# A change to a kernel

A Trainium2 kernel in raw Bass. Each change is traced through the code before it is run; then its result is given, and at the end why.

## The inputs

From the reference program:

~~~python
D_MODEL = 1024
BATCH = 1
SEQ = 512
DEPTH = 1
N_MIXERS = 2
N_ATTN_LAYERS = (DEPTH + N_MIXERS - 1) // N_MIXERS
N_FOURIER_LAYERS = DEPTH // N_MIXERS
N_DIFF_HEADS = 8
DIFF_HEAD_DIM = D_MODEL // N_DIFF_HEADS // 2
DIFF_V_DIM = 2 * DIFF_HEAD_DIM
Q_BLOCK = 128
N_FOURIER_GROUPS = 4
FOURIER_GROUP_DIM = D_MODEL // N_FOURIER_GROUPS
N_EXPERT_GROUPS = 4
EXPERTS_PER_GROUP = 4
N_EXPERTS = N_EXPERT_GROUPS * EXPERTS_PER_GROUP
EXPERT_TOP_K = 2
D_EXPERT = D_MODEL // 2
N_ADA = 6
ADA_INIT_SCALE = 0.5
EPS = 1e-6
DEPTH_2 = 2
N_ATTN_HEADS = 8
HEAD_DIM = D_MODEL // 16
ATTN_DIM = N_ATTN_HEADS * HEAD_DIM
FORGET_BIAS_MEAN = 3.0
POOL_WINDOWS = (2, 4, 8, 16)
N_POOL_GROUPS = len(POOL_WINDOWS)
POOL_GROUP_DIM = D_MODEL // 8
POOL_DIM = N_POOL_GROUPS * POOL_GROUP_DIM
EVEN_IN_DIM = 3 * ATTN_DIM + N_ATTN_HEADS + POOL_DIM
EVEN_MIX_DIM = ATTN_DIM + POOL_DIM
CONV_DIM = D_MODEL
CONV_WIDTH = 31
D_FF = 2816
FFN_CONV_WIDTH = 3
N_EVEN = (DEPTH_2 + 1) // 2
def setup_inputs(seed=0):
    out = dict(first_inputs(seed))
    for name, value in second_inputs(seed + 1).items():
        if name != "x":
            out[name + "_2"] = value
    return out
def setup_inputs(seed=0):
    import zlib
    import numpy as np
    out = dict(_drawn_inputs(seed))
    spreads = {}
    factors = {'norm_mix': 5.969,
     'norm_ffn': 4.306,
     'attn_lam_q1': 200.0,
     'attn_lam_k1': 53.16,
     'attn_lam_q2': 8.0,
     'attn_lam_k2': 8.0,
     'attn_subln': 6.316,
     'router_group_b': 8.0,
     'router_expert_b': 8.0,
     'even_q_norm_g_2': 6.118,
     'even_k_norm_g_2': 4.964,
     'odd_dw_b_2': 3.254,
     'odd_ln_b_2': 6.627,
     'ffn_conv_b_2': 3.172}
    for name, (base, spread) in spreads.items():
        noise = np.random.default_rng([zlib.crc32(name.encode()), seed]).standard_normal(out[name].shape)
        drawn = base * np.exp(spread * noise) if base else spread * noise
        out[name] = __import__('jax').numpy.asarray(drawn.astype(out[name].dtype))
    for name, factor in factors.items():
        out[name] = (out[name] * factor).astype(out[name].dtype)
    return out
~~~

## The kernel

This version passes the check below. Parts that the changes do not touch are left out, as marked.

~~~python
from contextlib import ExitStack
import concourse.bass as bass
from concourse import mybir
F32 = mybir.dt.float32
F32R = mybir.dt.float32r
I32 = mybir.dt.int32
U32 = mybir.dt.uint32
ALU = mybir.AluOpType
ACT = mybir.ActivationFunctionType
AX = mybir.AxisListType
P = 128
T = 512
NT = T // P
D = 1024
KC = D // P
H = 8
DH = 64
NE = 16
# ... lines 19 to 28 left out
PARTS_M = 6
# ... lines 30 to 41 left out
LAST_FIRST = [KC - 1, KC - 2] + list(range(KC - 2))
# ... lines 43 to 74 left out
CONST = Cols([("eps", 1), ("eps2", 1), ("one", 1), ("pick", NT * P), ("ident", P), ("upto", P), ("before", P), ("dist", 2 * T - P), ("causal", P),
# ... lines 76 to 82 left out
class Stream:
    def __init__(self, sem, name, src, raw, hi, lo, loaded=None, before=0):
        self.src, self.raw, self.hi, self.lo = src, raw, hi, lo
        self.loaded = [sem(f"{name}_loaded{s}") for s in range(SLOTS)] if loaded is None else loaded
        self.before = before
# ... lines 88 to 90 left out
    def load(self, sp, i, c, src_i=None):
        s = c % SLOTS
        j = i if src_i is None else src_i
# ... lines 94 to 101 left out
    def split_lo(self, dve, i, c):
        s = c % SLOTS
        dve.wait_ge(self.hi_done, i * SLOTS + (c + 1))
        dve.tensor_tensor(self.lo[:, s, :], self.raw[:, s, :], self.hi[:, s, :].bitcast(F32),
                          ALU.subtract).then_inc(self.lo_done, 1)
# ... lines 107 to 125 left out
        loaded, before = self.loaded[c % RING]
# ... lines 127 to 129 left out
    def split_lo(self, dve, base, c):
        dve.wait_ge(self.hi_done, base + (c + 1))
        dve.tensor_tensor(self.lo[c % PARTS_M], self.ring[:, c % RING], self.hi[c % PARTS_M].bitcast(F32),
                          ALU.subtract).then_inc(self.lo_done, 1)
# ... lines 134 to 139 left out
def build(nc, a, out):
    ctx = ExitStack()
    with ctx:
# ... lines 143 to 244 left out
        with ExitStack() as st:
# ... lines 246 to 250 left out
            y_tok = sb("y_tok", [P, 2, NT, D], stack=st)
# ... lines 252 to 295 left out
        ps = ctx.enter_context(nc.psum_tensor("ps", [P, 8, T], F32))
# ... lines 297 to 320 left out
        def C(name, i=0, w=None):
            s = CONST[name]
            return const[:, s] if w is None else const[:, s.start + i:s.start + i + w]
        def PR(name, i=0, w=None):
            s = PARAM[name]
            return param[:, s] if w is None else param[:, s.start + i:s.start + i + w]
# ... lines 327 to 338 left out
        sm = ExpertStream(sem, a["w_m"], ring, [w_hi[:, s] for s in range(SLOTS)] + [m_hi[:, s] for s in range(PARTS_M - SLOTS)],
                          [w_lo[:, s] for s in range(SLOTS)] + [m_lo[:, s] for s in range(PARTS_M - SLOTS)],
                          [(loaded, 16 * A_GROUPS) for loaded in sa.loaded] + [(in_x, 16), (in_const, 16),
                           (in_x1, 16), (in_param, 48)] + [(landed, 16) for landed in in_ada[SLOTS:]])
        ones_done, cond_done = sems("ones_done cond_done")
        ada_step, mod_done, rb_copied = sems("ada_step mod_done rb_copied")
        late_done = sem("late_done")
        x_new, sq_done, sq_free = sems("x_new sq_done sq_free")
        std_done, rstd_done, rms_step, rb_done = sems("std_done rstd_done rms_step rb_done")
        t_done, hhi_done, hlo_done = sems("t_done hhi_done hlo_done")
        acc_free, v_mm, v_out = sems("acc_free v_mm v_out")
        lam_step, lam_mm, lam_e = sems("lam_step lam_mm lam_e")
        hd_ready, s_ready, s_free, nm_ready, exp_ready = sems("hd_ready s_ready s_free nm_ready exp_ready")
        r_ready, c_ready, a_ready = sems("r_ready c_ready a_ready")
        tr_ready, pt_ready, o_ready, o_copied, o_squared = sems("tr_ready pt_ready o_ready o_copied o_squared")
        o_std_done, o_r_done, o_scaled, o_tr = sems("o_std_done o_r_done o_scaled o_tr")
        h_turned, h_tok_done, shift_done, h_stored, router_mm = sems("h_turned h_tok_done shift_done h_stored router_mm")
        wr_step, bias_mm, gain_diag_done, shift_in, std_split = sems("wr_step bias_mm gain_diag_done shift_in std_split")
        route, route_sel, route_exp, rounds_done = sems("route route_sel route_exp rounds_done")
        onehot_done, slots_done, slot_idx, iota_done, idx_ready = sems("onehot_done slots_done slot_idx iota_done idx_ready")
        first_turned, first_hi, first_lo = lam_mm, bias_mm, wr_step
        rows_known, std_hi_done, row_parts = route, shift_in, gain_diag_done
        ROW_STEPS = 5
        e_turned, e_hi_done, e_lo_done = sems("e_turned e_hi_done e_lo_done")
        silu_done, hid_done, hid_turned, hid_hi_done, hid_lo_done = sems(
# ... lines 364 to 370 stand in the diff
        wf_hi_done, f_mm, f_copied = lam_e, v_mm, cond_done
        wf_done = sem("wf_done")
        f_step, f_exp = sems("f_step f_exp")
        negc_done, glu_zero = ones_done, rb_copied
        sel_done = sem("sel_done")
        c_stored, c_spread = in_c, y_loaded
        win_step, mix_step, mixed_done, pool_mm = sems("win_step mix_step mixed_done pool_mm")
        g_ck, g_nck, g_s, g_free, g_nm, g_exp, g_r, g_p = sems(
            "g_ck g_nck g_s g_free g_nm g_exp g_r g_p")
        g_tr, g_pt, g_o, g_hi, g_lo = sems("g_tr g_pt g_o g_hi g_lo")
        tap0, tap1, conv_done, silu2, gv_done, ghi_done, glo_done, down_done = sems(
            "tap0 tap1 conv_done silu2 gv_done ghi_done glo_done down_done")
        z_done, r_kept_done = sems("z_done r_kept_done")
        pe_taps = sem("pe_taps")
        taps_in, blocks_done = w2_in, sel_done
        m_spread, d_squared, m_rows, d_new = g_tr, g_pt, g_nm, g_exp
        shifted_in = [sem(f"shifted_in{p}") for p in range(2)]
        sig_done, glu_done, dve_tap, prod_done, part_step, part_done, centred, ln_silu = sems(
            "sig_done glu_done dve_tap prod_done part_step part_done centred ln_silu")
        def shifted_rows(p, g, first, sets):
            n = SHIFTS * (sets - 1) + T
            rows = glu[32 * g:32 * (g + 1), p, first:first + n]
# ... lines 393 to 395 left out
        def _(sp):
# ... lines 397 to 435 left out
            for c in range(8):
                sm.load(sp, 0, 0, c)
            for t in range(NT):
                store_tokens(t)
            for c in range(8, RING):
                sm.load(sp, 0, 0, c)
            sp.wait_ge(rounds_done, 1)
            n_rounds = sp.value_load(rounds[0:1, 0:1], min_val=1, max_val=NT)
            with sp.Fori(1, n_rounds * NE) as n:
                e = n & (NE - 1)
                sp.lower_val(e)
                for c in range(RING):
                    sm.load(sp, n * 12, e, c)
            sp.wait_ge(y_free, n_rounds * NE)
            for t in range(NT):
                for choice in range(2):
                    row = choice * T + t * P
                    sp.dma_start(y_tok[:, choice, t], y_dram[row:row + P]).then_inc(y_loaded[t], 16)
# ... lines 454 to 496 left out
            for n, m in enumerate(LAST_FIRST):
# ... lines 498 to 501 left out
        def _(act):
            norm = [0]
            def rms_square(n, j, k, ready=None, src=x, sem=x_new):
                if j == 0:
                    sqrt_table()
                if ready is not None:
# ... lines 508 to 510 left out
            def squares_of_both(ready):
                for j, k in enumerate(LAST_FIRST):
# ... lines 513 to 523 left out
            def split_and_square(stream, i, c0, blocks, n, ready, done=0, behind=None, gain=None):
                for c in range(KC + 1):
                    if done <= c < blocks:
                        stream.split_hi(act, i, c0 + c + AHEAD)
                    if c:
                        if gain is not None:
                            gained_hi(c - 1, gain, ready)
                        rms_square(n, c - 1, c - 1, ready)
                    if behind is not None and c in behind:
                        behind[c]()
            def rms_std(n):
                act.wait_ge(sq_free, 4 + KC * (n + 1))
                act.activation(std, ps[:, sum_bank(n), 0:P], ACT.Sqrt, bias=C("eps"), scale=1.0 / D).then_inc(std_done, 1)
            def hi_parts(at, bias=None, after={}):
                for k in range(KC):
                    act.wait_ge(t_done, at + k + 1)
                    if bias is None:
# ... lines 541 to 564 left out
            def stage_bias(h):
                if h >= 2:
                    act.wait_ge(s_free, NT * (h - 1))
                act.activation(hd_bias[:, h % 2], C("dist"), ACT.Copy, scale=C("slope", h, 1)).then_inc(hd_ready, 1)
# ... lines 569 to 605 left out
            def root_of_o(h0, h1):
                act.wait_ge(o_squared, NT * h1)
                act.activation(o_std[:, :, h0:h1], o_ssq[:, :, h0:h1], ACT.Sqrt, bias=C("eps"), scale=1.0 / P)\
# ... lines 609 to 650 left out
            def gain_diagonals():
                act.wait_ge(mod_done, KC + 1)
                for k in range(KC):
                    act.activation(gain_diag[k], C("ident"), ACT.Copy, scale=scale2[:, k:k + 1]).then_inc(gain_diag_done, 1)
            def shift_by_chunks():
# ... lines 656 to 658 left out
                act.activation(e_hi[:], by_chunks, ACT.Copy).then_inc(shift_done, 1)
                act.activation(shift_rows[:].rearrange("q (k p) -> q k p", k=KC), by_chunks, ACT.Copy, scale=shift_lo_row)\
                   .then_inc(shift_done, 1)
# ... lines 662 to 666 left out
            act.sem_inc(std_split, NT)
            act.activation(scrap[:, 1:2], ones[:, 0:1], ACT.Exp)
            act.sem_inc(silu_done, 1)
            act.sem_inc(y_evicted, 1)
            act.wait_ge(rstd_done, 2)
            for t in range(NT):
# ... lines 673 to 675 left out
                if t < 2:
                    act.wait_ge(route_sel, t + 1)
                    act.activation((r44[:, 1], r4[:, 9])[t], (r44[:, 0], r4[:, 8])[t], ACT.Exp).then_inc(route_exp, 1)
            act.wait_ge(rounds_done, 1)
            n_rounds = act.value_load(rounds[0:1, 0:1], min_val=1, max_val=NT)
# ... lines 681 to 683 left out
            def gate_silu(base, c, n):
                sm.multiplied(act, base, c)
                act.wait_ge(hid_done, n + 1)
                act.activation(e_silu[:], ps[:, 2], ACT.Silu).then_inc(silu_done, 1)
            def hidden_hi(n, dst=None):
                act.wait_ge(hid_turned, n + 2)
                act.activation((hid_hi[:] if dst is None else dst).rearrange("p f c -> p (f c)"), ps[:, 4], ACT.Copy)\
                   .then_inc(hid_hi_done, 1)
            def evict_y(base, c, n, s, bank=5):
                sm.multiplied(act, base, c)
                act.wait_ge(y_free, n + 1)
                act.activation(e_y[s][:].rearrange("p (b c) -> p b c", b=2), ps[:, bank:bank + 2], ACT.Copy).then_inc(y_evicted, 1)
            def expert_act(r, e, s):
# ... lines 697 to 699 left out
                for c in range(8, 20):
                    if not last or c + AHEAD_M < 24:
                        sm.split_hi(act, base, lap, c + AHEAD_M)
                    if c == 12:
                        hidden_hi(n - 1)
                    if c == 13:
                        gate_silu(base, 11, n)
                    if c == 16 and not last:
                        expert_tokens_hi(n + 1)
                    if c == 18 and last:
                        hidden_hi(n, e_hi[:, 0:FEC])
                evict_y(base, 19, n - 1, 1 - s)
                if last:
                    act.wait_ge(y_evicted, n + 1)
                    act.activation(late_hi[0], e_y[0][:], ACT.Copy).then_inc(late_hi_done, 1)
            with act.Fori(0, n_rounds) as r:
                base, lap = r * (12 * NE), r * NE
                act.wait_ge(late_hi_done, r + NT)
                for c in range(AHEAD_M):
                    sm.split_hi(act, base, lap, c)
                    if c == 1:
                        act.wait_ge(first_turned, r + 2)
                        act.activation(e0_hi[:, 0:KC // 2].rearrange("p k c -> p (k c)"), ps[:, FIRST], ACT.Copy).then_inc(first_hi, 1)
                act.wait_ge(e_turned, r * NE + 3)
                act.activation(e0_hi[:, KC // 2:].rearrange("p k c -> p (k c)"), ps[:, FIRST + 1], ACT.Copy).then_inc(e_hi_done, 1)
                for c in range(8):
# ... lines 726 to 731 stand in the diff
                    expert_act(r, m * 2 + 2, 0)
                expert_act(r, NE - 1, 1)
                evict_y(base, 12 * NE - 1, r * NE + (NE - 1), 1, 0)
            act.wait_ge(y_evicted, n_rounds * NE + 1)
            act.activation(late_hi[1], e_y[1][:], ACT.Copy).then_inc(late_hi_done, 1)
            sqrt_table()
            sb_.split_hi(act, 0, 0)
            squares_of_both(KC)
            act.wait_ge(rms_step, 2)
            act.activation(std, rms_t[:, 0], ACT.Sqrt, bias=C("eps2"), scale=1.0 / D).then_inc(std_done, 1)
            act.activation(rms_t[:, 1], ps[:, SSQ, 0:P], ACT.Sqrt, bias=C("eps"), scale=1.0 / D).then_inc(std_done, 1)
            act.sem_inc(sq_done, KC)
            act.wait_ge(w2_in, 32)
            act.activation(wf_hi[:], w_f[:], ACT.Copy).then_inc(wf_hi_done, 1)
            sb_.split_hi(act, 0, 1)
            hi_parts(2 * KC, after={2: 2, 5: 3})
            for c in range(Q2, Q2 + 3):
                sb_.split_hi(act, 0, c)
            act.wait_ge(f_mm, V_MM + 1)
            act.activation(negc[0:H], ps[0:H, 4], ACT.Copy).then_inc(f_copied, 1)
            sb_.multiplied(act, 0, SLOTS - 1)
            for t in range(NT):
# ... lines 754 to 761 left out
            def ln_qk(i, key):
                act.wait_ge(b_ms, 2 * i + key + 1)
                bank = SSQ if i else 2 + key
                act.activation(sq2[:, key], ps[:, bank], ACT.Ln, bias=C("eps")).then_inc(b_ln, 1)
# ... lines 766 to 875 left out
            rms_squares(5, ready=4 * KC, order=LAST_FIRST)
# ... lines 877 to 920 left out
            act.activation(std, d_var, ACT.Sqrt, bias=C("eps")).then_inc(std_done, 1)
# ... lines 922 to 930 left out
        def _(pe):
            def rms_sum(n, k, src=None):
                pe.wait_ge(sq_done, KC * n + k + 1)
                sum_of(tmp[:, k % 4] if src is None else src[:, k], 0, k == 0, k == KC - 1, bank=sum_bank(n))
            def sum_of(sq, at, first, end, by=None, bank=SSQ, free=True):
                for t in range(NT):
                    last = pe.matmul(ps[32 * t:32 * (t + 1), bank, at:at + P], ones[:, 0:32] if by is None else by, sq[:, t * P:(t + 1) * P],
                                     start=first, stop=end, skip_group_check=True, tile_position=(0, 32 * t))
# ... lines 939 to 947 left out
            def spread(rows, bank, done=rb_done):
                for t in range(NT):
                    last = pe.matmul(ps[:, bank, t * P:(t + 1) * P], C("pick", t * P, P), rows, start=True, stop=True,
                                     skip_group_check=True)
                last.then_inc(done, 1)
            def unread(n, bank=2):
                for _ in range(n):
                    pe.matmul(ps[:, bank], C("ident"), const[:, 0:T], start=True, stop=True, skip_group_check=True)
# ... lines 956 to 966 left out
            def product(dst, w, k, first, last, src_hi=None, src_lo=None):
                hi, lo = w
                a_hi = h_hi[:, k] if src_hi is None else src_hi
                a_lo = h_lo[:, k] if src_lo is None else src_lo
                pe.matmul(dst, hi, a_hi, start=first, stop=False, skip_group_check=True)
                pe.matmul(dst, hi, a_lo, start=False, stop=False, skip_group_check=True)
                return pe.matmul(dst, lo, a_hi, start=False, stop=last, skip_group_check=True)
            def two_products(i, c, banks, at=None, stream=sb_, between=None, src=None):
                stream.ready(pe, i, c + 1)
                for k in range(KC):
                    if between is not None:
                        between(k)
                    if at is not None and at(k) is not None:
                        parts_made(k, at(k))
                    for n in range(2):
                        last = product(ps[:, banks + n], stream.parts(c + n, k), k, k == 0, k == KC - 1,
                                       *(() if src is None else (src[0][:, k], src[1][:, k])))
                        if k == KC - 1:
                            last.then_inc(stream.used, 1)
            def product_t(dst, w, k, t, first, last):
                hi, lo = w
                tok = slice(t * P, (t + 1) * P)
                pe.matmul(dst, h_hi[:, k, tok], hi, start=first, stop=False, skip_group_check=True)
                pe.matmul(dst, h_lo[:, k, tok], hi, start=False, stop=False, skip_group_check=True)
                return pe.matmul(dst, h_hi[:, k, tok], lo, start=False, stop=last, skip_group_check=True)
# ... lines 992 to 1017 left out
            def scores(g):
# ... lines 1019 to 1023 left out
                for half in range(2):
                    d = slice(half * DH, (half + 1) * DH)
                    last = pe.matmul(ps[:, s_bank(g) + half], hd_qk[d, h % 2, 0, q * P:(q + 1) * P], hd_qk[d, h % 2, 1, :],
                                     start=True, stop=True, skip_group_check=True)
                last.then_inc(s_ready, 1)
            def turn(g):
# ... lines 1030 to 1032 left out
                for k in range(NT):
                    last = pe.transpose(ps[:, 4, k * P:(k + 1) * P], at_p[:, g % 2 * 2, k * P:(k + 1) * P],
                                        C("ident"))
                last.then_inc(tr_ready, 1)
            def values(g):
# ... lines 1038 to 1041 left out
                for k in range(NT):
                    last = pe.matmul(ps[:, 5 + g % 2, 0:P], at_pt[:, g % 2, k], v[:, k, h * P:(h + 1) * P],
                                     start=(k == 0), stop=(k == NT - 1), skip_group_check=True)
                last.then_inc(o_ready, 1)
            def turn_o(h):
# ... lines 1047 to 1051 left out
                for t in range(NT):
                    last = pe.transpose(ps[:, o_bank(h), t * P:(t + 1) * P], o[:, t, h * P:(h + 1) * P], C("ident"))
# ... lines 1054 to 1062 left out
            def logits(k):
                for t in range(NT):
                    last = pe.matmul(ps[:, RB, t * (NG + NE):(t + 1) * (NG + NE)], x[:, k, t * P:(t + 1) * P], w_r[:, k],
                                     start=(k == 0 and t == 0), stop=(k == KC - 1), skip_group_check=True)
# ... lines 1067 to 1072 left out
            def turn_scaled(k, t):
                return pe.matmul(ps[:, turned_at(t) + k // 4, k % 4 * P:(k % 4 + 1) * P], x[:, k, t * P:(t + 1) * P],
                                 gain_diag[k], start=(k % 4 == 0), stop=False, skip_group_check=True)
# ... lines 1076 to 1079 left out
            pe.wait_ge(lam_step, 2)
            pe.matmul(ps[:, RB, LAM_AT:LAM_AT + 2], ones[0:DH, :], lam_prod[0:DH, :], start=True, stop=True,
                      skip_group_check=True).then_inc(lam_mm, 1)
# ... lines 1083 to 1114 left out
            for m in range(2, KC):
# ... lines 1116 to 1118 left out
                for k in range(KC):
                    last = product(ps[:, p_bank(m)], sa.parts(m, k), k, k == 0, k == KC - 1)
                    if m == 2 and k == 0:
                        pe.wait_ge(wr_step, 2)
                        pe.matmul(ps[:, 0, 0:NG + NE], ones[:], wr_sum, start=True, stop=True, skip_group_check=True)\
# ... lines 1124 to 1150 left out
            pe.matmul(ps[:, SSQ, R_AT:R_AT + NT], std, C("pick").rearrange("p (t c) -> p t c", t=NT)[:, :, 0], start=True,
                      stop=True, skip_group_check=True).then_inc(rb_done, 1)
# ... lines 1153 to 1155 left out
            def add_shift(t):
                rows = slice(32 * t, 32 * (t + 1))
                for b in range(2):
                    last = pe.matmul(ps[:, turned_at(t) + b], std_parts[rows, 1], e_lo[rows, b * NT:(b + 1) * NT], start=False,
                                     stop=True, skip_group_check=True)
# ... lines 1161 to 1169 left out
            pe.wait_ge(route_sel, 3)
            pe.matmul(ps[:, RB, 0:NT * NE], C("before"), r16[:, 0], start=True, stop=False, skip_group_check=True)
            for d in range(1, NT + 1):
                last = pe.matmul(ps[:, RB, d * NE:(NT + 1) * NE], ones[:], r16[:, 0, 0:NT + 1 - d], start=False,
                                 stop=(d == NT), skip_group_check=True)
# ... lines 1175 to 1179 left out
            def slots_of(made):
                pe.wait_ge(onehot_done, made)
                for b in range(2 * NT):
                    last = pe.matmul(ps[:, SSQ, 0:NE * FIELDS], onehot[:, b // NT, b % NT],
                                     tok_table[:, b].rearrange("p e f -> p (e f)"), start=(b == 0), stop=(b == 2 * NT - 1),
                                     skip_group_check=True)
                last.then_inc(slots_done, 1)
            def turn_tokens(pair, n, s):
                pe.wait_ge(fetched[s], pair * 16 + 16)
                pe.wait_ge(e_lo_done, n + 1)
                for k in range(KC):
                    last = pe.transpose(ps[:, k // 4, k % 4 * P:(k % 4 + 1) * P], e_x[s][:, k * P:(k + 1) * P], C("ident"))
                last.then_inc(e_turned, 1)
            def gather_first(r):
                n = r * NE
                pe.wait_ge(onehot_done, r * 3 + 1)
                pe.wait_ge(y_evicted, n + 1)
                for b in range(2):
                    for t in range(NT):
                        if b == 0:
                            pe.wait_ge(h_tok_done, max(t + 1, 3))
                        for j in range(KC // 2):
                            k = b * (KC // 2) + j
                            last = pe.matmul(ps[:, FIRST + b, j * P:(j + 1) * P], h_tok[:, t, k * P:(k + 1) * P], first_of[:, t].bitcast(F32),
                                             start=(t == 0 and j == 0), stop=(t == NT - 1), skip_group_check=True)
                    last.then_inc(e_turned if b else first_turned, 1)
                    if b == 0:
                        slots_of(r * 3 + 3)
# ... lines 1208 to 1214 stand in the diff
                    sm.ready(pe, base, c0 + b)
                    for j in range(2):
                        hi, lo = sm.parts(c0 + b, j, FE)
                        k = 2 * b + j
                        pe.matmul(ps[:, bank], x_hi[:, k], hi, start=(k == 0), stop=False, skip_group_check=True)
                        pe.matmul(ps[:, bank], x_lo[:, k], hi, start=False, stop=False, skip_group_check=True)
                        last = pe.matmul(ps[:, bank], x_hi[:, k], lo, start=False, stop=(k == KC - 1), skip_group_check=True)
                    last.then_inc(sm.used, 1)
            def turn_hidden(n):
                pe.wait_ge(hid_done, n + 2)
                pe.wait_ge(hid_lo_done, n + 1)
                for f in range(FEC):
                    last = pe.transpose(ps[:, 4, f * P:(f + 1) * P], e_hid[:, f * P:(f + 1) * P], C("ident"))
                last.then_inc(hid_turned, 1)
            def expert_down(base, c0, n, bank=5, src=None, turned_in=None):
                s_hi, s_lo = src or (hid_hi, hid_lo)
                pe.wait_ge(hid_lo_done, n + 2)
                if src is None:
                    pe.wait_ge(y_evicted, n + 1)
                for f in range(FEC):
                    if f == turned_in:
                        turn_hidden(n + 1)
                    sm.ready(pe, base, c0 + f)
                    for half in range(2):
                        hi, lo = sm.parts(c0 + f, half, T)
                        dst = ps[:, bank + half]
                        pe.matmul(dst, s_hi[:, f], hi, start=(f == 0), stop=False, skip_group_check=True)
                        pe.matmul(dst, s_lo[:, f], hi, start=False, stop=False, skip_group_check=True)
                        last = pe.matmul(dst, s_hi[:, f], lo, start=False, stop=(f == FEC - 1), skip_group_check=True)
                    last.then_inc(sm.used, 1)
# ... lines 1245 to 1254 left out
                expert_down(base, 16, n - 1, turned_in=2 if isinstance(e, int) else None)
            pe.sem_inc(sm.used, PARTS_M)
            pe.sem_inc(e_turned, 2)
            pe.sem_inc(hid_turned, 1)
            pe.wait_ge(rounds_done, 1)
            n_rounds = pe.value_load(rounds[0:1, 0:1], min_val=1, max_val=NT)
            with pe.Fori(0, n_rounds) as r:
                n = r * NE
                gather_first(r)
                pe.wait_ge(first_lo, r + 5)
                pe.wait_ge(silu_done, n + 1)
                expert_in(r * (12 * NE), 0, 2, n + 2, (e0_hi, e0_lo))
                pe.wait_ge(hid_done, n + 1)
                expert_in(r * (12 * NE), 4, 3, None, (e0_hi, e0_lo), lambda: turn_tokens(r * (NE // 2), n + 1, 1))
                with pe.Fori(0, NE // 2 - 1) as m:
                    pe.wait_ge(e_lo_done, r * NE + m * 2 + 3)
                    expert_pe(r, m * 2 + 1, r * (NE // 2 - 1) + m, 1)
                    pe.wait_ge(e_lo_done, r * NE + m * 2 + 4)
                    expert_pe(r, m * 2 + 2, r * (NE // 2) + m + 1, 0)
                pe.wait_ge(e_lo_done, r * NE + (NE + 1))
                expert_pe(r, NE - 1, 0, 1)
# ... lines 1276 to 1287 stand in the diff
                    for part in (late_hi, late_lo):
                        last = pe.matmul(ps[:, k], part[j][:, k * P:(k + 1) * P], onehot[:, j].rearrange("p t c -> p (t c)"),
                                         start=False, stop=(j == LATE - 1 and part is late_lo), skip_group_check=True)
                last.then_inc(y_turned, 1)
            pe.wait_ge(x_new, KC + 2)
            for j, k in enumerate(LAST_FIRST):
                pe.wait_ge(sq_done, 2 * KC + j + 1)
                sum_of(tmp[:, j % 4], 0, j == 0, j == KC - 1)
                sum_of(tmp[:, j % 4], P, False, j == KC - 1, gain_sq[:, k])
            unread(2)
            pe.wait_ge(rstd_done, 3)
            spread(rstd, RB)
            unread(2)
            pe.wait_ge(wf_done, 1)
            for c in range(SLOTS):
                sb_.ready(pe, 0, c)
                for k in (2 * c, 2 * c + 1):
                    parts_made(k, 2 * KC)
                    for t in range(NT):
                        last = product_t(ps[:, t], sb_.parts(c, k % 2, T), k, t, k == 0, k == KC - 1)
                    gates = product(ps[0:H, 4], (wf_hi[:, k], wf_lo[:, k]), k, k == 0, k == KC - 1)
                last.then_inc(sb_.used, 1)
# ... lines 1310 to 1342 left out
            def mean_square(i, key):
# ... lines 1344 to 1351 left out
                pe.matmul(ps[:, bank], C("pair"), sq2[:, key], start=True, stop=True, skip_group_check=True).then_inc(b_ms, 1)
            def turn_logits():
                pe.wait_ge(f_copied, 1 + 1)
                for t in range(NT):
                    last = pe.transpose(ps[:, RB, t * H:(t + 1) * H], negc[0:H, t * P:(t + 1) * P],
                                        const[0:H, CONST["ident"].start:CONST["ident"].start + H])
                last.then_inc(f_mm, 1)
            def running_sum():
                pe.wait_ge(f_step, 4)
                first = True
                for t in range(NT):
                    for j in range(t + 1):
                        last = pe.matmul(ps[:, RB, (NT + t) * H:(NT + t + 1) * H], C("upto") if j == t else ones[:],
                                         fl[:, 4, j * H:(j + 1) * H], start=first, stop=(j == t), skip_group_check=True)
                        first = False
                last.then_inc(f_mm, 1)
            def turn_sum():
                pe.wait_ge(f_step, 5)
                for t in range(NT):
                    last = pe.transpose(ps[0:H, RB, t * P:(t + 1) * P], cq[:, t], C("ident"))
                last.then_inc(f_mm, 1)
            def first_neg_c():
                pe.wait_ge(negc_done, 1 + 1)
                pe.wait_ge(sel_done, 1)
                pe.matmul(ps[:, 0], sel[0:H, 0], negc[0:H], start=True, stop=True, skip_group_check=True).then_inc(g_ck, 1)
            def pooled(g):
# ... lines 1378 to 1382 left out
                pe.matmul(ps[:, SSQ], w_pool[:, g], win[:, g, 16:], start=True, stop=True, skip_group_check=True)\
                  .then_inc(pool_mm, 1)
            def g_scores(both):
# ... lines 1386 to 1392 left out
                for j in range(2):
                    d = slice(j * DH, (j + 1) * DH)
                    pe.matmul(ps[:, 2 * j, 0:(q + 1) * P], qk2[d, i % 2, 0, q * P:(q + 1) * P], qk2[d, i % 2, 1, 0:(q + 1) * P],
                              start=True, stop=False, skip_group_check=True)
                for j in range(2):
                    pe.matmul(ps[:, 2 * j, q * P:(q + 1) * P], C("ident"), C("causal"), start=False, stop=True,
                              skip_group_check=True).then_inc(g_s, 1)
            def g_turn(g):
# ... lines 1401 to 1403 left out
                for k in range(head_step(g)[2] + 1):
                    last = pe.transpose(ps[:, 4, k * P:(k + 1) * P], tmp[:, g % 4, k * P:(k + 1) * P], C("ident"))
                last.then_inc(g_tr, 1)
            def g_values(both):
# ... lines 1408 to 1411 left out
                for k in range(q + 1):
                    for j in range(2):
                        last = pe.matmul(ps[j * DH:(j + 1) * DH, RB, 0:P], v2[:, k, i * P + j * DH:i * P + (j + 1) * DH], pt2[:, j, k],
                                         start=(k == 0), stop=(k == q), skip_group_check=True, tile_position=(0, j * DH))
# ... lines 1416 to 1492 left out
            def ffn_pe(f, n, h_at, i0, c0):
# ... lines 1494 to 1508 left out
                two_products(i0, c0, 0, lambda k: h_at, between=statistics)
# ... lines 1510 to 1527 left out
                def down(i, c, k, first, last_k):
                    sb_.ready(pe, i, c)
                    for m in LAST_FIRST:
                        last = product(ps[:, m], sb_.parts(c, m), None, first, last_k, gv_hi[:, k], gv_lo[:, k])
                        if last_k and m != LAST_FIRST[-1]:
# ... lines 1533 to 1545 left out
            def taps(it, p, last=False):
# ... lines 1547 to 1552 left out
                for n in range(sets):
                    for g in range(GROUPS):
                        done = pe.matmul(ps[32 * g:32 * (g + 1), 4 + p], blocks[:, at + (g * sets + n)],
                                         shifted[:, p, g, SHIFTS * n:SHIFTS * n + T], start=(n == 0), stop=(n == sets - 1),
                                         skip_group_check=True, tile_position=(0, 32 * g))
# ... lines 1558 to 1597 left out
        def _(dve):
# ... lines 1599 to 1601 left out
            def normalise(h_at, gain, bias=None, after={}):
# ... lines 1603 to 1605 left out
                def lo(k):
                    dve.wait_ge(hhi_done, h_at + k + 1)
                    if bias is None:
# ... lines 1609 to 1624 left out
            for n in range(2):
                dve.tensor_tensor(lam_prod[0:DH, n:n + 1], PR("lam", 2 * n, 1)[0:DH], PR("lam", 2 * n + 1, 1)[0:DH],
                                  ALU.mult).then_inc(lam_step, 1)
            dve.tensor_scalar(subln[:], PR("subln"), 1.0 - LAM_INIT, None, ALU.mult).then_inc(lam_step, 1)
# ... lines 1629 to 1661 left out
            dve.tensor_tensor(neg_lam[:, 0:1], lam_exp[:, 1:2], lam_exp[:, 0:1], ALU.subtract).then_inc(lam_step, 1)
            dve.wait_ge(lam_step, 4)
            dve.tensor_scalar(neg_lam[:, 1:2], neg_lam[:, 0:1], LAM_INIT, None, ALU.subtract).then_inc(lam_step, 1)
            dve.wait_ge(lam_step, 5)
# ... lines 1666 to 1759 left out
            link(dve.tensor_reduce(out=row_kind[:, 0:4], in_=C("ident").rearrange("p (t c) -> p c t", t=NT)[:, 0:4], axis=AX.X,
# ... lines 1761 to 1797 left out
            dve.wait_ge(shift_done, 2)
# ... lines 1799 to 1803 left out
            dve.sem_inc(sm.lo_done, RING)
# ... lines 1805 to 1808 left out
            pri = over(C("pri"), 1, T4)
# ... lines 1810 to 1816 left out
            for n in range(3):
                link(dve.tensor_copy(numbers[:, n // 2, n % 2], C("tok")))
            link(dve.tensor_scalar(numbers[:, 1, 1], C("tok"), float(T), None, ALU.add))
            for j in range(LATE):
                link(dve.tensor_scalar(dst_late[:, j:j + 1], C("tok")[:, 0:1], FAR, float(2 * T + j), ALU.mult, ALU.add))
            dve.tensor_scalar(iota_r[:], C("iota"), 1.0, None, ALU.add).then_inc(iota_done, 1)
# ... lines 1823 to 1842 left out
            pri_all = over(C("pri"), 1, [P, NT * NG, 4])
# ... lines 1844 to 1867 left out
            dve.tensor_tensor(r44[:, 0], group_lg, over(group_top, 2, T4), ALU.subtract).then_inc(route_sel, 1)
# ... lines 1869 to 1881 left out
            dve.tensor_reduce(out=r4[:, 8], in_=r44[:, 7], axis=AX.X, op=ALU.add).then_inc(route_sel, 1)
# ... lines 1883 to 1885 left out
            dve.tensor_tensor(r16[:, 0], r16[:, 1], r16[:, 2], ALU.add).then_inc(route_sel, 1)
# ... lines 1887 to 1926 left out
                   .then_inc(e_lo_done, 1)
            def hidden_lo(n, hi=hid_hi[:], lo=hid_lo[:]):
                dve.wait_ge(hid_hi_done, n + 1)
                dve.tensor_tensor(lo.rearrange("p f c -> p (f c)"), ps[:, 4], hi.bitcast(F32).rearrange("p f c -> p (f c)"),
                                  ALU.subtract).then_inc(hid_lo_done, 1)
            def hidden(base, c, n, e):
                dve.wait_ge(silu_done, n + 2)
                dve.wait_ge(hid_turned, n + 1)
                sm.multiplied(dve, base, c)
                gate = slot_gate[:, e:e + 1] if isinstance(e, int) else slot_gate[:, bass.ds(e, 1)]
                dve.scalar_tensor_tensor(out=e_hid[:], in0=ps[:, 3], scalar=gate, in1=e_silu[:], op0=ALU.mult,
                                         op1=ALU.mult).then_inc(hid_done, 1)
            def expert_dve(r, e):
                n = r * NE + e
                base = r * (12 * NE) + (e * 12 - 12)
                last = isinstance(e, int)
                for c in range(8, 20):
                    if not last or c + AHEAD_M < 24:
                        sm.split_lo(dve, base, c + AHEAD_M)
                    if c == 12:
                        hidden_lo(n - 1)
                    if c == 16:
# ... lines 1949 to 1956 stand in the diff
                dve.tensor_scalar(iota_r[:], iota_r[:], float(P), None, ALU.add).then_inc(iota_done, 1)
                dve.wait_ge(iota_done, r + 2)
                first_wanted()
                slots_wanted()
            dve.sem_inc(hid_done, 1)
            dve.sem_inc(hid_lo_done, 1)
            dve.sem_inc(e_lo_done, 1)
            dve.wait_ge(rounds_done, 1)
# ... lines 1965 to 1970 stand in the diff
                dve.wait_ge(slot_idx, r * 3 + 1)
                dve.scalar_tensor_tensor(out=slot_rows_f[:], in0=over(slot_table[:, :, 2], 1, [P, 2, NE]), scalar=-4096.0,
                                         in1=slot_table[:, :, 0:2].rearrange("p e f -> p f e"), op0=ALU.mult, op1=ALU.add)\
                   .then_inc(slot_idx, 1)
# ... lines 1975 to 1981 stand in the diff
                sm.split_lo(dve, base, 1)
                sm.split_lo(dve, base, 2)
                dve.wait_ge(e_hi_done, r * NE + 1)
                dve.tensor_tensor(e0_lo[:, KC // 2:].rearrange("p k c -> p (k c)"), ps[:, FIRST + 1],
                                  e0_hi[:, KC // 2:].bitcast(F32).rearrange("p k c -> p (k c)"), ALU.subtract).then_inc(e_lo_done, 1)
# ... lines 1987 to 1995 stand in the diff
            dve.wait_ge(sm.lo_done, n_rounds * (12 * NE) + RING)
            dve.sem_inc(sb_.lo_done, SLOTS)
# ... lines 1998 to 2004 stand in the diff
            dve.wait_ge(slots_done, n_rounds)
            for j in range(LATE):
                dve.tensor_tensor(onehot[:, j], over(token_at[:, j], 2, [P, NT, P]), over(C("iota"), 1, [P, NT, P]),
                                  ALU.is_equal).then_inc(late_lo_done, 1)
            for j in range(LATE):
                dve.wait_ge(late_hi_done, n_rounds + (NT + j))
                dve.tensor_tensor(late_lo[j], e_y[j][:], late_hi[j].bitcast(F32), ALU.subtract).then_inc(late_lo_done, 1)
            gain = over(PR("norm_final"), 2, [P, KC, 32])
            dve.tensor_tensor(gain_sq, gain, gain, ALU.mult)
            for n, k in enumerate(LAST_FIRST):
                dve.wait_ge(y_turned, n + 1)
                dve.scalar_tensor_tensor(out=x[:, k], in0=ps[:, k], scalar=mod[:, 5 * KC + k:5 * KC + k + 1],
                                         in1=x[:, k], op0=ALU.mult, op1=ALU.add).then_inc(x_new, 1)
            sb_.split_lo(dve, 0, 0)
            dve.tensor_tensor(gain_e[:], PR("norm_final"), PR("even_norm"), ALU.mult)
            dve.wait_ge(sq_free, 4 + KC * 4)
            dve.tensor_scalar(rms_t[:, 3], ps[:, SSQ, 0:P], C("eps"), None, ALU.mult).then_inc(rms_step, 1)
            dve.wait_ge(rms_step, 1)
            dve.tensor_tensor(rms_t[:, 0], ps[:, SSQ, P:2 * P], rms_t[:, 3], ALU.add).then_inc(rms_step, 1)
            dve.wait_ge(std_done, 3)
            dve.reciprocal(rstd, std).then_inc(rstd_done, 1)
            dve.wait_ge(std_done, 4)
# ... lines 2027 to 2039 left out
            dve.tensor_copy(sel[0:H, 0], const[0:H, CONST["ident"].start:CONST["ident"].start + 1].broadcast_to([H, P]))\
# ... lines 2041 to 2067 left out
            def mix(g):
                w = win[:, g]
                dve.wait_ge(win_step, (g + 1) * (g + 2) // 2)
                dve.tensor_tensor(fix16[:, g % 2], w[:, 16:32], C("invcount", 16 * g, 16), ALU.mult).then_inc(mix_step, 1)
# ... lines 2072 to 2156 left out
            def ffn_dve(f, n, h_at, i0, c0):
# ... lines 2158 to 2198 left out
                for n, m in enumerate(LAST_FIRST):
# ... lines 2200 to 2331 left out
        def _(pool):
            def settle(slot):
                return pool.tensor_tensor(pool_carrier[:, slot:slot + 1], C("one"), C("one"), ALU.mult)
# ... lines 2335 to 2346 left out
            pool.wait_ge(shift_done, 2)
            pool.memset(e_x[1][:], 0.0).then_inc(zeroed, 1)
            pool.wait_ge(rounds_done, 1)
            n_rounds = pool.value_load(rounds[0:1, 0:1], min_val=1, max_val=NT)
# ... lines 2351 to 2365 left out
            def scatter(r, e, s, copied):
                pool.tensor_copy(dst_e[:, s:s + 1], column(slot_dst, e)).then_inc(idx_ready, 1)
                pool.wait_ge(idx_ready, copied)
                pool.wait_ge(y_evicted, r * NE + e + 2)
# ... lines 2370 to 2372 left out
            def scatter_late(r):
                pool.wait_ge(idx_ready, r * COPIES + 1)
                pool.wait_ge(y_evicted, r * NE + 1)
# ... lines 2376 to 2381 left out
            def scattered_to(r, e):
                pool.wait_ge(scattered, r * (16 * NE) + e * 16 + (16 * LATE + 16))
                settle(2).then_inc(y_free, 1)
            with pool.Fori(0, n_rounds) as r:
                pool.wait_ge(slot_idx, r * 3 + 3)
                done = r * COPIES
                gather(r, 1, 1, done + 2)
                gather(r, 2, 0, done + 3)
                scatter_late(r)
                gather(r, 3, 1, done + 4)
                gather(r, 4, 0, done + 5)
                scatter(r, 0, 0, done + 6)
                with pool.Fori(0, NE // 2 - 3) as m:
                    gather(r, m * 2 + 5, 1, done + m * 4 + 7)
                    scattered_to(r, m * 2)
                    scatter(r, m * 2 + 1, 1, done + m * 4 + 8)
                    gather(r, m * 2 + 6, 0, done + m * 4 + 9)
                    scattered_to(r, m * 2 + 1)
                    scatter(r, m * 2 + 2, 0, done + m * 4 + 10)
                gather(r, NE - 1, 1, done + (2 * NE - 5))
                for e in range(NE - 5, NE - LATE):
                    scattered_to(r, e - 1)
# ... lines 2404 to 2409 stand in the diff
            pool.memset(u2[:, :, 0:16], 0.0).then_inc(zeroed, 1)
            pool.wait_ge(zeroed, Y_ZEROED + 4)
            def window(g, d):
                n, w = g * (g + 1) // 2 + d, 2 ** d
                src = u2[:, g] if d == 0 else win[:, g] if (g - d) % 2 else win_tmp[:]
                dst = win_tmp[:] if (g - d) % 2 else win[:, g]
                if d == 0:
                    pool.wait_ge(zeroed, Y_ZEROED + 4)
                    pool.wait_ge(u2_done, g + 1)
                else:
                    pool.wait_ge(win_step, n)
                pool.tensor_tensor(dst[:, 2 * w - 1:], src[:, 2 * w - 1:], src[:, w - 1:16 + T - w], ALU.add)\
                   .then_inc(win_step, 1)
            for g in range(NG):
                for d in range(g + 1):
                    window(g, d)
            add_squares(4)
            pool.wait_ge(x_new, 5 * KC)
            settle(0)
            pool.sem_inc(part_done, 2)
            pool.sem_inc(part_step, 4)
            pool.wait_ge(taps_in, 32 + 16)
# ... lines 2432 to 2468 left out
def constants():
# ... lines 2470 to 2473 left out
    f[:, CONST["ident"]] = p == c
# ... lines 2475 to 2567 left out
~~~

## The check

Each version is built for the chip and then run in the instruction-level simulator with its race detector on. The run must end, and the outputs must be finite and agree with the reference within bounds. A version can fail by a data race, a semaphore race, a deadlock, NaN or inf, wrong values, a read of memory that it has not written, or a refusal by the build. The simulator fills memory that was never written with NaN and refuses most reads of bytes that still belong to an earlier tile.

## Change 1, to the kernel above

~~~diff
--- before.py
+++ after.py
@@ -364,7 +364,7 @@
             "silu_done hid_done hid_turned hid_hi_done hid_lo_done")
         y_evicted, scattered, y_free, y_added, y_turned = sems("y_evicted scattered y_free y_added y_turned")
         y_loaded = in_ada
-        late_step, late_hi_done, late_lo_done = lam_step, std_split, route_sel
+        late_step, late_hi_done, late_lo_done, y_last_added = lam_step, std_split, route_sel, shift_done
         out_sem = sem("out_sem")
         w2_in, b_sq, b_ms, b_ln, b_rt, qk_new = sems("w2_in b_sq b_ms b_ln b_rt qk_new")
         v2_done, zeroed, u2_done = sems("v2_done zeroed u2_done")
@@ -726,6 +726,7 @@
                     sm.split_hi(act, base, lap, c + AHEAD_M)
                     if c == 5:
                         gate_silu(base, 3, r * NE)
+                    if c == 6:
                         expert_tokens_hi(r * NE + 1)
                 with act.Fori(0, NE // 2 - 1) as m:
                     expert_act(r, m * 2 + 1, 1)
@@ -1208,7 +1209,7 @@
             def expert_in(base, c0, bank, second_half=None, src=None, between=None):
                 x_hi, x_lo = src or (e_hi, e_lo)
                 for b in range(4):
-                    if b == 1 and between is not None:
+                    if b == 2 and between is not None:
                         between()
                     if b == 2 and second_half is not None:
                         pe.wait_ge(e_lo_done, second_half)
@@ -1276,12 +1277,21 @@
                 expert_down(r * (12 * NE), 12 * NE - 4, r * NE + (NE - 1), 0, (e_hi, e_lo))
             pe.wait_ge(sm.used, n_rounds * (12 * NE) + PARTS_M)
             pe.sem_inc(sb_.used, SLOTS)
+            def turn_y(t, k):
+                pe.matmul(ps[:, k, t * P:(t + 1) * P], y_tok[:, 0, t, k * P:(k + 1) * P], C("ident"), start=(t == 0),
+                          stop=False, is_transpose=True, skip_group_check=True)
+            pe.wait_ge(y_evicted, n_rounds * NE)
+            for t in range(NT):
+                if t == NT - 1:
+                    pe.wait_ge(y_last_added, 2 + 1)
+                else:
+                    pe.wait_ge(y_added, t + 1)
+                for k in (7, 6, 2, 3, 4, 5):
+                    turn_y(t, k)
             pe.wait_ge(y_evicted, n_rounds * NE + 1)
-            pe.wait_ge(y_added, NT)
-            for k in LAST_FIRST:
+            for k in range(2):
                 for t in range(NT):
-                    pe.matmul(ps[:, k, t * P:(t + 1) * P], y_tok[:, 0, t, k * P:(k + 1) * P], C("ident"), start=(t == 0),
-                              stop=False, is_transpose=True, skip_group_check=True)
+                    turn_y(t, k)
             pe.wait_ge(late_lo_done, 3 + 2 * LATE)
             for k in LAST_FIRST:
                 for j in range(LATE):
@@ -1949,8 +1959,6 @@
                         hidden(base, 15, n, e)
                         if not last:
                             expert_tokens_lo(n + 1)
-                    if last and c == 10:
-                        next_round(r)
                     if last and c == 17:
                         hidden_lo(n, e_hi[:, 0:FEC], e_lo[:, 0:FEC])
             def next_round(r):
@@ -1965,6 +1973,7 @@
             n_rounds = dve.value_load(rounds[0:1, 0:1], min_val=1, max_val=NT)
             with dve.Fori(0, n_rounds) as r:
                 base = r * (12 * NE)
+                sm.split_lo(dve, base, 0)
                 dve.wait_ge(slots_done, r + 1)
                 dve.wait_ge(idx_ready, r * COPIES + 1)
                 dve.tensor_copy(slot_table[:].rearrange("p e f -> p (e f)"), ps[:, SSQ, 0:NE * FIELDS]).then_inc(slot_idx, 1)
@@ -1975,7 +1984,6 @@
                 dve.wait_ge(slot_idx, r * 3 + 2)
                 dve.tensor_scalar(slot_rows[:], slot_rows_f[:], 4096.0, None, ALU.add).then_inc(slot_idx, 1)
                 dve.tensor_tensor(slot_gate[:], slot_table[:, :, 3], slot_table[:, :, 4], ALU.add)
-                sm.split_lo(dve, base, 0)
                 dve.wait_ge(first_hi, r + 2)
                 dve.tensor_tensor(e0_lo[:, 0:KC // 2].rearrange("p k c -> p (k c)"), ps[:, FIRST],
                                   e0_hi[:, 0:KC // 2].bitcast(F32).rearrange("p k c -> p (k c)"), ALU.subtract).then_inc(first_lo, 1)
@@ -1987,9 +1995,10 @@
                 sm.split_lo(dve, base, 3)
                 for c in range(4, 8 + AHEAD_M):
                     sm.split_lo(dve, base, c)
-                    if c == 9:
+                    if c == 10:
                         expert_tokens_lo(r * NE + 1)
                 hidden(base, 7, r * NE, 0)
+                next_round(r)
                 with dve.Fori(1, NE - 1) as e:
                     expert_dve(r, e)
                 expert_dve(r, NE - 1)
@@ -1998,7 +2007,7 @@
             for t in range(NT):
                 dve.tensor_scalar(token_at[:, :, t], slot_rows_f[:, 0, NE - LATE:NE], 4096.0 - t * P, None, ALU.add)\
                     .then_inc(late_step, 1)
-            for t in range(NT):
+            for t in range(NT - 1):
                 dve.wait_ge(y_loaded[t], 16 + 32)
                 dve.tensor_tensor(y_tok[:, 0, t], y_tok[:, 0, t], y_tok[:, 1, t], ALU.add).then_inc(y_added, 1)
             dve.wait_ge(late_step, 5 + NT)
@@ -2404,6 +2413,8 @@
                     scatter(r, e, e % 2, done + (2 * NE - 4 + e - (NE - 5)))
                 pool.tensor_copy(dst_late[:], slot_dst[:, NE - LATE:NE]).then_inc(idx_ready, 1)
                 scattered_to(r, NE - LATE - 1)
+            pool.wait_ge(y_loaded[NT - 1], 16 + 32)
+            pool.tensor_tensor(y_tok[:, 0, NT - 1], y_tok[:, 0, NT - 1], y_tok[:, 1, NT - 1], ALU.add).then_inc(y_last_added, 1)
             pool.wait_ge(scattered, n_rounds * (16 * NE))
             pool.wait_ge(y_turned, KC)
             settle(0)
~~~

### Trace

1. Hunks in order.
 - Names: `y_last_added` becomes a second name of `shift_done`.
 - ACT: in the expert 0 loop `expert_tokens_hi(r * NE + 1)` moves from c == 5 to c == 6 (banks read after `e_turned`, buffer `e_hi`).
 - PE `expert_in`: `between()` moves from b == 1 to b == 2.
 - PE tail: the transposes of `y_tok` go t-outer over banks 7, 6, 2, 3, 4, 5 after `y_evicted >= n_rounds * NE`, then banks 0, 1 after one more. Waits are `y_added >= t + 1`, or `y_last_added >= 3` for t = 3.
 - DVE: `next_round(r)` (`iota_r`, `first_of`, `onehot`, `iota_done`, `onehot_done`) moves from the last expert to just after `hidden(base, 7, ...)`.
 - DVE: `sm.split_lo(dve, base, 0)` goes to the head of the round.
 - DVE: `expert_tokens_lo` moves from c == 9 to c == 10.
 - DVE tail: three adds instead of four.
 - Pool: the fourth add, after `y_loaded[NT - 1] >= 48`, incrementing `y_last_added`.

2. `shift_done` counts. Two ACT increments are printed, at `e_hi` and at `shift_rows`; DVE and Pool both wait for 2. Pool's new increment makes 3. Can Pool's increment satisfy an early wait of 2? Pool itself passed `pool.wait_ge(shift_done, 2)` before its rounds, and its add follows loads that SP issues after `y_free >= n_rounds * NE`. The DVE wait precedes DVE's round loop, which those evictions need. So 3 comes only from the Pool add, provided no left-out line increments the semaphore; lines 656-666 and 1799-1803 are only partly visible.

3. PE `between` for expert 0. `expert_in(..., 4, 3, None, ...)` has b = 0, 1, 2, 3 on chunks 4, 5, 6, 7. The turn now follows chunk 5. Could ACT block PE before chunk 5? ACT must have split 4 and 5, which come from `range(AHEAD_M)` or the first trips of `range(8)`. Six part slots mean chunk c needs chunk c - 6 multiplied. `AHEAD_M` is left out; the test `c + AHEAD_M < 24` with c up to 19 has an effect only from 5 up. With 5, trip c = 6 splits chunk 11, which needs chunk 5 multiplied; chunk 5 precedes the turn. With 4 it splits chunk 10, needing chunk 4. Then ACT waits for `e_turned`, which PE supplies without a wait on ACT's later work: `turn_tokens` waits `fetched` and `e_lo_done >= r*NE + 2`, that is the initial 1 plus expert 0's second half in round 0. Chunks 6 and 7 were split earlier. No cycle.

4. DVE side of the same shift. `split_lo` of 10 needs hi part 10, from ACT trip 5 or 6, ahead of `expert_tokens_hi` in both cases. Then `expert_tokens_lo` waits for ACT's hi part. Before that point DVE has made lo parts 4 to 10, so PE can run chunks 4 to 7. DVE goes on with the remaining parts after the tokens; PE does not need 11 before the turn. Closed.

5. `between` in `expert_pe`: its lines (1245 to 1254) are left out. If a callback is passed, it moves one chunk later within a group of four. ACT's `hidden_hi(n - 1)` is met at c = 12, after a split of chunk 17 (16 with the other value) that needs chunk 11 (10) multiplied, and `expert_tokens_hi` at c = 16 after one that needs chunk 15 (14). If a hidden turn sits in the up group, PE must do chunks 12 and 13 first; their parts exist, since splits run at least four ahead. If it sits in the gate group, it follows chunk 9. Neither blocks. A callback and a `second_half` wait now meet at b == 2, with the callback first; the printed call with `second_half` passes no callback, and `expert_pe` is entered after the complete `e_lo_done` wait.

6. `next_round` early: does PE still read `first_of` or `onehot`? In round r, `gather_first` reads `first_of` for b = 0 and 1. DVE has waited `e_hi_done >= r*NE + 1`, which ACT raises after `e_turned >= r*NE + 3`. That count is 2 initial, r*NE from earlier rounds and the b = 1 gather, so both reads have ended. `onehot` is read by `slots_of`, and DVE waited `slots_done >= r + 1`. Multiplication of chunk 7 is also awaited in `hidden`, so expert 0's own operands are finished.

7. Do the new values spoil a later reader? Within the rounds, `slot_table`, `slot_rows` and `slot_gate` are written only at the head of a round, not by the printed line of `next_round`. PE's next use of `onehot` is the next `gather_first`, in PE order after the last `expert_pe`, with waits `r * 3 + 1` and `r * 3 + 3`; the number of increments per round is unchanged. After the final round DVE rewrites `onehot` itself, after `slots_done >= n_rounds`. `iota_done >= r + 2` is still raised once per round. The bodies of `first_wanted` and `slots_wanted` are left out.

8. `split_lo(base, 0)` first: it waits `hi_done >= base + 1`. ACT makes part 0 before its `first_turned` wait, which sits at c == 1. The wait printed ahead of it is `late_hi_done >= r + NT`, met by `act.sem_inc(std_split, NT)` for r = 0 and by ACT itself for later rounds. ACT's last eviction needs PE's last down product, whose lo parts DVE had already made. No cycle. The lo slot's former chunk is six back and was released through `used` before the hi split. `lo_done` is still raised in chunk order. `slot_gate` is covered when `hidden` reads it: `hidden` waits for chunk 7 to be multiplied, which needs lo part 7, made by DVE after the `slot_gate` write.

9. PE tail banks. `y_evicted` starts at 1, so `n_rounds * NE` covers every expert but the last. The last but one used banks 5 and 6: free. Banks 2, 3, 4: the last `expert_down` waited `hid_lo_done >= n + 2`, which follows the silu, `hidden`, `hidden_hi` and `hidden_lo` reads. Bank 7 held slots if `SSQ` is there, and DVE read it at the head of the round. The last expert sits in banks 0 and 1, which still wait for `n_rounds * NE + 1`. No bank conflict follows.

10. Accumulation bits. The Trainium skill's PSUM page says a first matmul clears bits over the bank without clearing data. In each bank `start=(t == 0)` comes first, then t = 1, 2, 3 write disjoint columns. Putting t outside interleaves different banks only. The late products with `start=False` come after all of them and add. Values match the former order.

11. Pool add: all three operands are SBUF float32, legal there. SP's two loads of row tile 3 raise `y_loaded[3]` by 32 over its 16. Does Pool wait on something it must itself release? SP needs `y_free >= n_rounds * NE`; the last eviction in ACT needs that same count, and `scattered_to(r, NE - LATE - 1)` is inside the loop, before the new wait. The page on DMA says only the full count means landed; 48 is the full count of both loads.

12. Removal on DVE: `y_added` now ends at 3 and PE waits at most 3. The old `y_added >= NT` wait is gone, and no other is printed. A later use of `y_loaded` through `c_spread` belongs to the layer after `x_new`, after `y_turned`, after PE's wait on Pool, so it cannot feed Pool's 48. Pool's following waits, `scattered` and `y_turned`, are not needed by the add.

13. Weighing. No printed line gives a failure. The riskiest new access is Pool's write of `y_tok[:, 0, 3]` read by PE, closed by `pe.wait_ge(y_last_added, 2 + 1)`; next is the early rewrite of `first_of`, closed by the `e_hi_done` wait. Remaining doubt rests on left-out users of `shift_done` and any unseen callbacks. The forecast is a pass.

Verdict before the run: it passes the check (chance of passing: 84 in 100).

### Result

The version passed the check. It also gave the right result on a Trainium2 chip.

## Why change 1 passed

A near version failed with a data race:

~~~text
PsumBankConflict: PSUM bank conflict (core 0): PE WRITE(ps) and the earlier Activation READ(ps) both use PSUM bank 0, partitions 0-31, and nothing orders them: the earlier instruction is Activation instruction #511 and engine PE is only synchronized with Activation instructions through #509.
Prior Instruction I-1607 : ACT Activation wait:S[y_free]>=R[Activation_tmp_1546] out=[dt.float32@e_y1_set:[[1024, 128], [1, 1024]]] in=[dt.float32@ps_set:[[4096, 128], [1, 1024]], 0, 1, 0] func=ActivationFunctionType.Copy  update:S[y_evicted]++1
[cut]
~~~

From that version to this one:

~~~diff
--- before.py
+++ after.py
@@ -1287,8 +1287,8 @@
                 else:
                     pe.wait_ge(y_added, t + 1)
-                for k in LAST_FIRST[:KC - 2]:
+                for k in (7, 6, 2, 3, 4, 5):
                     turn_y(t, k)
             pe.wait_ge(y_evicted, n_rounds * NE + 1)
-            for k in LAST_FIRST[KC - 2:]:
+            for k in range(2):
                 for t in range(NT):
                     turn_y(t, k)
~~~

The easiest place to break is the PE tail, which now starts transposing while one eviction may still be pending. The wait `pe.wait_ge(y_evicted, n_rounds * NE)` covers the initial increment plus every expert but the last. The last call, `evict_y(base, 12 * NE - 1, r * NE + (NE - 1), 1, 0)`, reads 1024 columns from bank 0, so banks 0 and 1, and raises `y_evicted` to `n_rounds * NE + 1`. The first loop, `for k in (7, 6, 2, 3, 4, 5)`, leaves both banks out. `for k in range(2)` writes them only after `pe.wait_ge(y_evicted, n_rounds * NE + 1)`.

The near version used `LAST_FIRST[:KC - 2]`. `LAST_FIRST` is [7, 6, 0, 1, 2, 3, 4, 5], so that slice is 7, 6, 0, 1, 2, 3, and banks 0 and 1 were written before the final wait. Its message names this pair: a PE write of `ps` in bank 0 and the Activation read that writes `e_y1_set` and updates `y_evicted`, instruction #511, with PE synchronized only through #509.

The deciding rule is in the message and on the PSUM page of the Trainium skill: two engines on the same bank and quadrant must be ordered. The wait counts come from the code.

The trace in hindsight. The forecast was right. Step 9 decided it: "The last expert sits in banks 0 and 1, which still wait for `n_rounds * NE + 1`" is exactly what the near version violated. Step 13 ranked Pool's add as the riskiest access instead, though its closing line holds. Steps 2, 3, 5 and 7 rested partly on left-out lines: other users of `shift_done`, the value of `AHEAD_M`, any callbacks of `expert_pe`, and the bodies of `first_wanted` and `slots_wanted`. The pass settles these for the simulator's inputs; the separate chip run gave the right result too.

To carry over. When an early wait is weakened so that PE can start on some PSUM banks, expand the bank list by value and compare it with the banks the still pending eviction reads; a slice of a permuted list need not leave out the banks intended.
